# A change to a kernel

A Trainium2 kernel in Tile. Each change is traced through the code before it is run; then its result is given, and at the end why.

## The inputs

From the reference program:

~~~python
D_MODEL = 2048
BATCH = 1
SEQ = 256
DEPTH = 2
CHUNK = 64
N_A = DEPTH // 2
N_B = DEPTH - N_A
GDN_HEADS = 16
GDN_DK = 128
GDN_DV = 128
GDN_CONV = 4
GDN_QK_DIM = GDN_HEADS * GDN_DK
GDN_V_DIM = GDN_HEADS * GDN_DV
GDN_IN_DIM = 2 * GDN_QK_DIM + 2 * GDN_V_DIM + 2 * GDN_HEADS
DIFF_HEADS = 8
DIFF_DH = 128
DIFF_QK_DIM = DIFF_HEADS * 2 * DIFF_DH
DIFF_V_DIM = DIFF_HEADS * 2 * DIFF_DH
Q_BLOCK = 128
D_FF = 5632
FFN_CONV = 3
EPS = 1e-6
kernel_name = 'yoco_gdn_diffattn_convffn_trunk'
_drawn_inputs = setup_inputs
def setup_inputs(seed: int = 0) -> dict:
    key = jax.random.key(seed)
    ks = jax.random.split(key, 24)
    f32 = jnp.float32
    def dense(k, shape, fan_in):
        return jax.random.normal(k, shape, f32) * (fan_in ** -0.5)
    def gain(k, shape):
        return 1.0 + 0.02 * jax.random.normal(k, shape, f32)
    dt = jnp.exp(jax.random.uniform(ks[9], (N_A, GDN_HEADS), f32, math.log(1e-3), math.log(1e-1)))
    return {
        'x': jax.random.normal(ks[0], (BATCH, SEQ, D_MODEL), f32),
        'norm_mix_pre': gain(ks[1], (DEPTH, D_MODEL)),
        'norm_mix_post': gain(ks[2], (DEPTH, D_MODEL)),
        'norm_ffn_pre': gain(ks[3], (DEPTH, D_MODEL)),
        'norm_ffn_post': gain(ks[4], (DEPTH, D_MODEL)),
        'gdn_w_in': dense(ks[5], (N_A, D_MODEL, GDN_IN_DIM), D_MODEL),
        'gdn_conv_w': dense(ks[6], (N_A, GDN_CONV, 2 * GDN_QK_DIM + GDN_V_DIM), GDN_CONV),
        'gdn_a_log': jnp.log(jax.random.uniform(ks[7], (N_A, GDN_HEADS), f32, 1.0, 16.0)),
        'gdn_dt_bias': dt + jnp.log(-jnp.expm1(-dt)),
        'gdn_norm_w': gain(ks[8], (N_A, GDN_DV)),
        'gdn_w_out': dense(ks[10], (N_A, GDN_V_DIM, D_MODEL), GDN_V_DIM),
        'kv_norm_w': gain(ks[11], (D_MODEL,)),
        'w_kv': dense(ks[12], (D_MODEL, DIFF_QK_DIM + DIFF_V_DIM), D_MODEL),
        'diff_w_q': dense(ks[13], (N_B, D_MODEL, DIFF_QK_DIM), D_MODEL),
        'diff_lq1': 0.1 * jax.random.normal(ks[14], (N_B, DIFF_DH), f32),
        'diff_lk1': 0.1 * jax.random.normal(ks[15], (N_B, DIFF_DH), f32),
        'diff_lq2': 0.1 * jax.random.normal(ks[16], (N_B, DIFF_DH), f32),
        'diff_lk2': 0.1 * jax.random.normal(ks[17], (N_B, DIFF_DH), f32),
        'diff_subln_w': gain(ks[18], (N_B, 2 * DIFF_DH)),
        'diff_w_o': dense(ks[19], (N_B, DIFF_V_DIM, D_MODEL), DIFF_V_DIM),
        'ffn_w_up': dense(ks[20], (DEPTH, D_MODEL, 2 * D_FF), D_MODEL),
        'ffn_conv_w': dense(ks[21], (DEPTH, FFN_CONV, D_FF), FFN_CONV),
        'ffn_conv_b': 0.01 * jax.random.normal(ks[22], (DEPTH, D_FF), f32),
        'ffn_w_down': dense(ks[23], (DEPTH, D_FF, D_MODEL), D_FF),
    }
def setup_inputs(seed=0):
    import zlib
    import numpy as np
    out = dict(_drawn_inputs(seed))
    spreads = {}
    factors = {'norm_ffn_post': 3.147,
     'kv_norm_w': 13.01,
     'diff_subln_w': 41.512,
     'ffn_conv_b': 6.321,
     'diff_lq1': 2.889,
     'diff_lk1': 2.897}
    for name, (base, spread) in spreads.items():
        noise = np.random.default_rng([zlib.crc32(name.encode()), seed]).standard_normal(out[name].shape)
        drawn = base * np.exp(spread * noise) if base else spread * noise
        out[name] = __import__('jax').numpy.asarray(drawn.astype(out[name].dtype))
    for name, factor in factors.items():
        out[name] = (out[name] * factor).astype(out[name].dtype)
    return out
~~~

## The kernel

This version passes the check below.

~~~python
import math
import numpy as np
import concourse.bass as bass
import concourse.tile as tile
from concourse import mybir
F32 = mybir.dt.float32
BF16 = mybir.dt.bfloat16
F32R = mybir.dt.float32r
AF = mybir.ActivationFunctionType
ALU = mybir.AluOpType
AX = mybir.AxisListType
P = 128
D = 2048
S = 256
KD = D // P
NH = 16
DFF = 5632
NF = DFF // P
AH = 8
EPS = 1e-6
RAW, HI, LO = 4, 4, 4
LAG = 1
AHEAD = 5
FLIP = 3
WARM = 8
EARLY = 8
SIDE = 2
WP_AFTER = 7
UM_LAG, BACK_AT, MERGE_AT = 11, 31, 17
NEG = -1.0e30
LAMBDA_INIT = 0.8 - 0.6 * math.exp(-0.3)
PSUM = bass.MemoryType.PSUM
DRAM = bass.MemoryType.DRAM
def trunk(tc, a, out):
    nc = tc.nc
    with (
        tc.tile_pool(name="const", bufs=1) as cst,
        tc.tile_pool(name="stream", bufs=1) as stp,
        tc.tile_pool(name="big", bufs=15) as bigp,
        tc.tile_pool(name="res", bufs=1) as resp,
        tc.tile_pool(name="tmp", bufs=2) as tmp,
        tc.tile_pool(name="mm", bufs=4, space=PSUM) as mmp,
        tc.tile_pool(name="ax", bufs=4, space=PSUM) as axp,
        tc.tile_pool(name="scr", bufs=1, space=DRAM) as scr,
    ):
        Trunk(nc, tc, a, out, cst, stp, bigp, resp, tmp, mmp, axp, scr).run()
class Lazy:
    def __init__(self, trunk, name):
        self.trunk, self.name, self.tiles = trunk, name, {}
    def __getitem__(self, i):
        if i not in self.tiles:
            self.tiles[i] = self.trunk.q(f"{self.name}_{i}")
        return self.tiles[i]
class Split:
    def __init__(self, trunk, nk, name):
        self.trunk, self.name, self.nk, self.tiles = trunk, name, nk, {}
    def both(self, k):
        i = k // 4
        if i not in self.tiles:
            self.tiles[i] = self.trunk.q(f"{self.name}_{i}", F32R)
        b = (k % 4) * 512
        return self.tiles[i][:, b:b + 512]
    def hi(self, k):
        return self.both(k)[:, 0:256]
    def lo(self, k):
        return self.both(k)[:, 256:512]
    def lhs(self, k, tt):
        x = self.both(k)
        return x[:, tt * P:(tt + 1) * P], x[:, 256 + tt * P:256 + (tt + 1) * P]
class Trunk:
    def __init__(self, nc, tc, a, out, cst, stp, bigp, resp, tmp, mmp, axp, scr):
        self.nc, self.tc, self.a, self.out = nc, tc, a, out
        self.cst, self.stp, self.bigp, self.resp, self.tmp = cst, stp, bigp, resp, tmp
        self.mmp, self.axp, self.scr = mmp, axp, scr
        self.due, self.ahead = [], []
    def q(self, name, dtype=F32):
        return self.bigp.tile([P, 2048], dtype, tag="R", name=name)
    def qs(self, n, name, dtype=F32):
        return [self.q(f"{name}_{i}", dtype) for i in range(n)]
    def split(self, nk, name):
        return Split(self, nk, name)
    def ax(self, name):
        return self.axp.tile([P, 512], F32, tag="ax", name=name)
    def mm(self, name):
        return self.mmp.tile([P, 512], F32, tag="mm", name=name)
    def t(self, shape, name, tag, bufs=2, dtype=F32):
        return self.tmp.tile(shape, dtype, tag=tag, name=name, bufs=bufs)
    def constants(self):
        nc, cst, a = self.nc, self.cst, self.a
        self.ident = cst.tile([P, P], F32, name="ident")
        self.ones = cst.tile([P, P], F32, name="ones")
        nc.gpsimd.memset(self.ones, 1.0)
        nc.gpsimd.memset(self.ident, 0.0)
        nc.gpsimd.affine_select(
            out=self.ident, in_=self.ident, compare_op=ALU.not_equal, fill=1.0,
            base=0, pattern=[[-1, P]], channel_multiplier=1,
        )
        self.nhalf = cst.tile([P, 32], F32, name="nhalf")
        nc.gpsimd.memset(self.nhalf, -0.5)
        self.amask = cst.tile([P, S], F32, name="amask")
        nc.gpsimd.memset(self.amask, 0.0)
        nc.gpsimd.memset(self.amask[0:64, 192:256], NEG)
        def load(name, shape):
            x = cst.tile(shape, F32, name=f"c_{name}")
            nc.sync.dma_start(x, a[name])
            return x
        self.c = {
            "cols": load("cols", [P, 6, KD]),
        }
    def constants_rest(self):
        nc, cst, a = self.nc, self.cst, self.a
        def load(name, shape):
            x = cst.tile(shape, F32, name=f"c_{name}")
            nc.sync.dma_start(x, a[name])
            return x
        self.c |= {
            "gconv": load("gconv", [P, 48, 4]),
            "fconv": load("fconv", [P, 2, NF, 4]),
            "gates": load("gates", [P, 4]),
        }
        lam4 = self.t([P, 4, P], "lam4", "xx", bufs=3)
        nc.sync.dma_start(lam4, a["lams"].partition_broadcast(P))
        self.lam = cst.tile([P, 1], F32, name="lam")
        pr = self.t([P, 2, P], "lampr", "c256")
        nc.vector.tensor_tensor(pr, lam4[:, 0:4:2, :], lam4[:, 1:4:2, :], op=ALU.mult)
        sm = self.t([P, 2], "lamsm", "sm2")
        nc.vector.tensor_reduce(sm, pr, axis=AX.X, op=ALU.add)
        ex = self.t([P, 2], "lamex", "sm2")
        nc.scalar.activation(ex, sm, AF.Exp)
        nc.vector.tensor_tensor(self.lam, ex[:, 0:1], ex[:, 1:2], op=ALU.subtract)
        nc.vector.tensor_scalar(self.lam, self.lam, LAMBDA_INIT, None, op0=ALU.add)
        self.subw = cst.tile([P, 2], F32, name="subw")
        nc.vector.tensor_scalar(self.subw, self.c["gates"][:, 2:4], 1.0 - LAMBDA_INIT, None, op0=ALU.mult)
    def rsqrt(self, dst, src, scale):
        nc = self.nc
        n = dst.free_size()
        nc.gpsimd.tensor_scalar(dst, src, scale, EPS, op0=ALU.mult, op1=ALU.add)
        nc.gpsimd.tensor_tensor(dst, dst, self.nhalf[:, :n], op=ALU.pow)
    def after_halves(self, n, fn):
        self.due.append([n, fn])
    def raw(self, src, name):
        raw = self.stp.tile([P, 1024], F32, tag="raw", bufs=RAW, name=f"raw_{name}")
        if src is not None:
            self.nc.sync.dma_start(raw, src)
        return raw
    def half(self, src, name, apart=False):
        nc = self.nc
        for d in self.due:
            d[0] -= 1
            if d[0] < 0:
                d[1]()
        self.due = [d for d in self.due if d[0] >= 0]
        cut = 2 if self.ahead else 1
        raw = self.ahead.pop(0) if self.ahead else self.raw(src, name)
        if apart:
            x = self.q(f"held_{name}", F32R)
            hi, lo = x[:, 0:1024], x[:, 1024:2048]
        else:
            hi = self.stp.tile([P, 1024], F32R, tag="hi", bufs=HI, name=f"hi_{name}")
            lo = self.stp.tile([P, 1024], F32R, tag="lo", bufs=LO, name=f"lo_{name}")
        for i in range(cut):
            c = slice(i * 1024 // cut, (i + 1) * 1024 // cut)
            nc.scalar.copy(hi[:, c], raw[:, c])
            nc.vector.tensor_tensor(lo[:, c], raw[:, c], hi[:, c].bitcast(F32), op=ALU.subtract)
        return hi, lo
    def wstat(self, srcs, xT, name, early=0):
        ps = [self.mm(f"ps_{name}_{i}") for i in range(len(srcs))]
        for hf in range(2):
            parts = [self.half(src[hf], f"{name}_{i}_{hf}") for i, src in enumerate(srcs)]
            ks = range(hf * 8, hf * 8 + 8)
            self.wstat_half(ps, parts, list(range(hf * 8, hf * 8 + 8)), xT, early)
        return ps
    def wstat_half(self, ps, parts, ks, xT, early):
        nc = self.nc
        def high(k, i, tt=None):
            x, to = xT.both(k), ps[i]
            if tt is not None:
                x, to = (y.rearrange("p (a t) -> p a t", a=2)[:, :, tt * P:(tt + 1) * P] for y in (x, to))
            nc.tensor.matmul(to, parts[i][0][:, k % 8 * P:(k % 8 + 1) * P], x, start=(k == 0 and tt != 1), stop=False)
        def low(k, i):
            nc.tensor.matmul(ps[i][:, 256:512], parts[i][1][:, k % 8 * P:(k % 8 + 1) * P], xT.hi(k), start=False, stop=(k == KD - 1))
        each = [(k, i) for k in ks for i in range(len(ps))]
        ahead = [x for x in each if x[0] < early]
        for tt in range(2):
            for k, i in ahead:
                high(k, i, tt)
        for x in ahead:
            low(*x)
        rest = each[len(ahead):]
        for j in range(0, len(rest), 2):
            for x in rest[j:j + 2]:
                high(*x)
            for x in rest[j:j + 2]:
                low(*x)
    def wstats(self, srcs, xT, first, name):
        for o in self.wstat([srcs[i] for i in range(first)], xT, f"{name}_f", EARLY):
            yield o
        for i in range(first, srcs.shape[0]):
            yield self.wstat([srcs[i]], xT, f"{name}_{i}")[0]
    def add_halves(self, dst, ps, name, rows=slice(0, P), scaled=True):
        nc = self.nc
        c = self.t([P, S], f"c_{name}", "c256")
        nc.scalar.copy(c[rows], ps[rows, 256:512])
        nc.vector.tensor_tensor(dst, ps[rows, 0:256], c[rows], op=ALU.add)
        if scaled:
            nc.vector.tensor_tensor(dst, dst, self.rb[rows], op=ALU.mult)
    def xstat(self, src, nk, xT, evac, name, ahead=0):
        for nb in range(4):
            ps = [self.mm(f"ps_{name}_{nb}_{tt}") for tt in range(2)]
            n = nk // 2
            late = ahead if nb == 3 else 0
            held = []
            for kg in range(n):
                held.append((kg, self.half(src[nb, kg], f"{name}_{nb}_{kg}", apart=kg >= n - min(late, 4))))
                if kg < n - late:
                    for tt in range(2):
                        self.xstat_piece(ps[tt], xT, tt, held, nk)
                    held = []
            if not late or self.last:
                for tt in range(2):
                    self.xstat_piece(ps[tt], xT, tt, held, nk)
                    evac(nb, tt, ps[tt])
                continue
            self.xstat_piece(ps[0], xT, 0, held, nk)
            evac(nb, 0, ps[0])
            with self.tc.manual_schedule(engines={mybir.EngineType.PE}):
                self.xstat_piece(ps[1], xT, 1, held[:FLIP], nk)
                self.enter_first()
                self.xstat_piece(ps[1], xT, 1, held[FLIP:], nk)
            evac(nb, 1, ps[1])
    def xstat_piece(self, ps, xT, tt, held, nk):
        nc = self.nc
        for kg, (hi, lo) in held:
            for kk in range(2):
                k = kg * 2 + kk
                w = slice(kk * 512, (kk + 1) * 512)
                xh, xl = xT.lhs(k, tt)
                nc.tensor.matmul(ps, xh, hi[:, w], start=(k == 0), stop=False)
                nc.tensor.matmul(ps, xh, lo[:, w], start=False, stop=False)
                nc.tensor.matmul(ps, xl, hi[:, w], start=False, stop=(k == nk - 1))
    def square(self, tt, q):
        junk = self.t([P, 512], "jk", "junk", dtype=BF16)
        self.nc.scalar.activation(junk, self.h[:, tt, q * 512:(q + 1) * 512], AF.Square, accum_out=self.ssh[:, tt, q:q + 1])
    def flip(self, ps, at, k, tt):
        self.nc.tensor.transpose(ps[:, at:at + P], self.h[:, tt, k * P:(k + 1) * P], self.ident)
    def in_order(self):
        E = mybir.EngineType
        return self.tc.manual_schedule(engines={E.PE, E.DVE, E.Activation})
    def pair(self, name):
        return [self.ax(f"{name}_{i}") for i in range(2)]
    def enter_first(self):
        wi, xT, name, keep = self.entry
        with self.in_order():
            self.update(0, 0, 512)
            self.update(0, 512, 512)
            ps = self.pair(f"t0_{name}")
            for k in range(EARLY):
                self.flip(ps[k % 2], k // 2 * P, k, 0)
            for k in range(EARLY):
                self.put(xT, k, ps[k % 2][:, k // 2 * P:(k // 2 + 1) * P], wi, 0)
            if keep is not None:
                for i in range(2):
                    self.keep_half(keep, ps, i, 0)
            self.update(0, 1024, 512)
            self.update(0, 1536, 512)
    def keep_half(self, keep, ps, i, tt):
        dst = keep[0].rearrange("p (k i t) -> p k i t", i=2, t=S)[:, :, i, tt * P:(tt + 1) * P]
        self.nc.scalar.copy(dst, ps[i].rearrange("p (k t) -> p k t", t=P))
    def enter(self):
        nc = self.nc
        wi, xT, name, keep = self.entry
        split = EARLY if self.rp[0] is not None else 0
        with self.in_order():
            quads, sq = {}, list(range(8))
            def first(i):
                if i < 4 and i * 4 >= split:
                    quads[i] = self.pair(f"tr_{name}_{i}")
                    for j in range(4):
                        self.flip(quads[i][j % 2], j // 2 * S, i * 4 + j, 0)
            first(split // 4)
            self.update(1, 0, 256)
            for i in range(4):
                if i * 4 < split and i % 2 == 0:
                    ps = self.pair(f"t1_{name}_{i}")
                for e in range(2):
                    c = i * 512 + (e + 1) * 256
                    if c == 1536 and self.rp[0] is not None:
                        self.weigh(3, 1)
                    if c < D:
                        self.update(1, c, 256)
                    for j in (2 * e, 2 * e + 1):
                        k = i * 4 + j
                        if k < split:
                            self.flip(ps[k % 2], k // 2 * P, k, 1)
                        else:
                            self.flip(quads[i][j % 2], j // 2 * S + P, k, 1)
                    for j in (2 * e, 2 * e + 1):
                        k = i * 4 + j
                        if k < split:
                            self.put(xT, k, ps[k % 2][:, k // 2 * P:(k // 2 + 1) * P], wi, 1)
                        else:
                            self.put(xT, k, quads[i][j % 2][:, j // 2 * S:(j // 2 + 1) * S], wi)
                    if e == 0 and i * 4 >= split:
                        first(i + 1)
                    if split and (i >= 2 or e == 1):
                        self.square(*divmod(sq.pop(0), 4))
                if keep is not None:
                    for j in range(2):
                        if i * 4 >= split:
                            dst = keep[i // 2][:, i % 2 * 1024:(i % 2 + 1) * 1024].rearrange("p (k i t) -> p k i t", i=2, t=S)
                            nc.scalar.copy(dst[:, :, j, :], quads[i][j].rearrange("p (k t) -> p k t", t=S))
                        elif i * 4 + 4 == split:
                            self.keep_half(keep, ps, j, 1)
            for x in sq:
                self.square(*divmod(x, 4))
        self.r = self.t([P, 2], f"r_{name}", "rr")
        s1 = self.t([P, 2], f"s1_{name}", "sm1", bufs=4)
        nc.vector.tensor_reduce(s1, self.ssh, axis=AX.X, op=ALU.add)
        self.rsqrt(self.r, s1, 1.0 / D)
        pb = self.ax(f"rb_{name}")
        for tt in range(2):
            dg = self.t([P, P], f"dg_{name}{tt}", "jd")
            nc.vector.tensor_scalar(dg, self.ident, self.r[:, tt:tt + 1], None, op0=ALU.mult)
            nc.tensor.matmul(pb[:, tt * P:(tt + 1) * P], self.ones, dg, start=True, stop=True)
        self.rb = self.t([P, S], f"rb_{name}", "rb", bufs=1)
        nc.vector.tensor_copy(self.rb, pb[:, 0:256])
    def put(self, xT, k, src, wi, tt=None):
        nc = self.nc
        w = self.c["cols"][:, wi, k:k + 1]
        hi, lo = xT.hi(k), xT.lo(k)
        if tt is not None:
            hi, lo = (x[:, tt * P:(tt + 1) * P] for x in (hi, lo))
        nc.scalar.activation(hi, src, AF.Copy, scale=w)
        nc.vector.scalar_tensor_tensor(lo, src, w, hi.bitcast(F32), op0=ALU.mult, op1=ALU.subtract)
    def begin_post(self, which, name):
        self.mw = self.qs(2, f"mw_{name}")
        self.wp = self.q(f"wp_{name}")
        self.after_halves(WP_AFTER, lambda wp=self.wp: self.nc.sync.dma_start(wp, self.a["post"][which:which + 1, :].partition_broadcast(P)))
        self.ssp = self.t([P, 2, 4], f"ssp_{name}", "ss8")
    def evac_post(self, nb, tt, ps):
        nc = self.nc
        junk = self.t([P, 512], f"jp_{nb}_{tt}", "junk", dtype=BF16)
        nc.scalar.activation(junk, ps, AF.Square, accum_out=self.ssp[:, tt, nb:nb + 1])
        if nb == 3:
            s1 = self.t([P, 1], f"q1_{tt}", "sm1", bufs=4)
            nc.vector.tensor_reduce(s1, self.ssp[:, tt, :], axis=AX.X, op=ALU.add)
            self.rp[tt] = self.t([P, 1], f"qr_{tt}", "sm1b", bufs=4)
            self.rsqrt(self.rp[tt], s1, 1.0 / D)
        self.weigh = lambda nb, tt, ps=ps: nc.vector.tensor_tensor(
            self.mw[tt][:, nb * 512:(nb + 1) * 512], ps, self.wp[:, nb * 512:(nb + 1) * 512], op=ALU.mult)
        if nb < 3 or tt == 0 or self.last:
            self.weigh(nb, tt)
        if nb == 3 and tt == 0:
            self.ssh = self.t([P, 2, 4], "ssh", "ss8")
            if self.last:
                for q in range(4):
                    self.update(0, q * 512, 512)
    def update(self, tt, c, n):
        if self.rp[tt] is not None:
            sl = slice(c, c + n)
            return self.nc.vector.scalar_tensor_tensor(self.h[:, tt, sl], self.mw[tt][:, sl], self.rp[tt], self.h[:, tt, sl], op0=ALU.mult, op1=ALU.add)
    def gdn(self):
        nc, a = self.nc, self.a
        self.constants()
        self.rp = [None, None]
        self.ssh = self.t([P, 2, 4], "ssh", "ss8")
        xT = self.split(KD, "xT_in")
        first = [a["w_in"][64], a["w_in"][16], a["w_in"][0]]
        def load(q):
            sl = slice(q * 512, (q + 1) * 512)
            for tt in range(2):
                nc.sync.dma_start(self.h[:, tt, sl], a["x"][tt * P:(tt + 1) * P, sl])
        warm = self.mm("warm")
        for _ in range(WARM):
            nc.tensor.matmul(warm[:, 0:P], self.ones, self.ones, start=True, stop=True)
        self.ahead = [self.raw(None, f"first{i}") for i in range(3)]
        for i in range(2):
            load(i)
            for src, raw in zip(first, self.ahead):
                c = slice(i * 512, (i + 1) * 512)
                nc.sync.dma_start(raw[:, c], src[0][:, c])
        load(2)
        load(3)
        self.entry = (0, xT, "in", None)
        self.enter()
        self.constants_rest()
        gate, *qk = self.wstat(first, xT, "in")
        ma1 = self.qs(4, "ma1")
        ma2 = self.qs(2, "ma2")
        szt = self.qs(2, "sz")
        MA1 = [ma1[h // 4].rearrange("p (h a i) -> p h a i", h=4, a=2)[:, h % 4] for h in range(NH)]
        MA2 = [ma2[h // 8].rearrange("p (h a i) -> p h a i", h=8, a=2)[:, h % 8] for h in range(NH)]
        SZ = [szt[h // 8][:, (h % 8) * S:(h % 8 + 1) * S] for h in range(NH)]
        beta = self.gates_and_decays(gate, ma1, ma2, szt)
        g = {n: self.cst.tile([P, 2, NH], F32, name=n) for n in ("ssk", "ssq", "cc", "negc", "rbt", "rq")}
        dram = lambda n, shape: self.scr.tile(shape, F32, name=n)
        self.um, self.uc = dram("um_d", [P, 32, 32]), dram("uc_d", [P, 32])
        self.ut, self.un = dram("ut_d", [P, 32, 32]), dram("un_d", [P, 32, 32])
        late = []
        def multiply(h, kq):
            self.products(h, kq, MA1, MA2, g)
            if h % 4 == 3:
                self.after_halves(UM_LAG, lambda: self.units_out(h // 4, ma1, ma2))
        for h in range(NH):
            if h > 0:
                qk = self.wstat([a["w_in"][16 + h]], xT, f"k{h}")
            kq = self.t([P, 2, S], f"kq{h}", "xx", bufs=3)
            self.conv_silu(kq[:, 0, :], qk[0], 16 + h)
            if h > 0:
                qk.append(self.wstat([a["w_in"][h]], xT, f"q{h}")[0])
            self.conv_silu(kq[:, 1, :], qk[1], h)
            late.append((h, kq))
            if len(late) > LAG:
                multiply(*late.pop(0))
        for x in late:
            multiply(*x)
        cc, negc, rb, rq = g["cc"], g["negc"], g["rbt"], g["rq"]
        nc.vector.tensor_scalar(cc, g["ssk"], EPS, None, op0=ALU.add)
        nc.vector.reciprocal(cc, cc)
        nc.vector.tensor_tensor(cc, cc, beta, op=ALU.mult)
        nc.vector.tensor_scalar(negc, cc, -1.0, None, op0=ALU.mult)
        t128 = self.qs(2, "t128")
        T128 = [t.rearrange("p (h i) -> p h i", h=NH) for t in t128]
        units = self.q("units")
        pt = self.ax("cT_ps")
        nc.tensor.transpose(pt[0:32, 0:P], cc.rearrange("p a h -> p (a h)"), self.ident)
        cT = self.t([32, P], "cT", "jq")
        nc.vector.tensor_copy(cT, pt[0:32, 0:P])
        def scales():
            for p in range(2):
                nc.sync.dma_start(
                    self.uc[p * 64:(p + 1) * 64].rearrange("(b h) i -> h b i", b=4),
                    cT[p * NH:(p + 1) * NH].rearrange("h (b i) -> h b i", b=4))
        def eliminate():
            self.back = self.eliminate(cT, T128, units)
            fl = lambda x: x.rearrange("p a h -> p (a h)")
            self.rsqrt(fl(rb), fl(g["ssk"]), 1.0)
            nc.gpsimd.tensor_tensor(rb, rb, beta, op=ALU.mult)
            self.rsqrt(fl(rq), fl(g["ssq"]), 1.0)
            nc.gpsimd.tensor_scalar(rq, rq, P ** -0.5, None, op0=ALU.mult)
        self.after_halves(UM_LAG, scales)
        self.after_halves(UM_LAG + 2, eliminate)
        self.after_halves(BACK_AT, lambda: self.back[0]())
        self.after_halves(BACK_AT + 2, lambda: self.back[1]())
        oT = self.split(KD, "oT_gdn")
        late, heads, n = [], [], 0
        for kind, h in [("z", h) for h in range(NH)] + [("v", h) for h in range(NH)]:
            if n == MERGE_AT:
                self.merge(ma1, ma2, cc, T128, units)
            n += 1
            ps = self.wstat([a["w_in"][(48 if kind == "z" else 32) + h]], xT, f"{kind}{h}")[0]
            if kind == "z":
                s = self.t([P, S], f"zs{h}", "s256")
                self.add_halves(s, ps, f"z{h}")
                nc.scalar.activation(SZ[h], s, AF.Silu)
            else:
                vT = self.t([P, S], f"vT{h}", "vT", bufs=3)
                self.conv_silu(vT, ps, 32 + h)
                late.append((h, vT))
            while n > MERGE_AT and len(late) > 1:
                heads.append(self.head(*late.pop(0), MA1, MA2, T128, negc, rb, rq))
                if len(heads) > 1:
                    self.head_end(*heads.pop(0), SZ, oT)
        heads.append(self.head(*late.pop(0), MA1, MA2, T128, negc, rb, rq))
        for i, x in enumerate(heads):
            self.after_halves(1 + 2 * i, lambda x=x: self.head_end(*x, SZ, oT))
        self.begin_post(0, "gdn")
        self.entry = (1, self.split(KD, "xT_f0"), "f0", None)
        self.xstat(a["w_out"], KD, oT, self.evac_post, "wo", ahead=AHEAD)
    def products(self, h, kq, MA1, MA2, g):
        nc = self.nc
        m1, m2 = MA1[h], MA2[h]
        p1 = self.ax(f"p1_{h}")
        nc.tensor.matmul(p1, kq[:, 0, 0:P], kq.rearrange("p a t -> p (a t)"), start=True, stop=True)
        p2 = self.ax(f"p2_{h}")
        nc.tensor.matmul(p2[:, 0:256], kq[:, 0, P:S], kq[:, :, P:S], start=True, stop=True)
        for p in range(2):
            qt = p2[:, 256 + p * P:256 + (p + 1) * P]
            nc.tensor.transpose(qt, kq[:, 1, p * P:(p + 1) * P], self.ident)
            junk = self.t([P, P], f"jq{h}{p}", "jq")
            nc.scalar.activation(junk, qt, AF.Square, accum_out=g["ssq"][:, p, h:h + 1])
        for p, pp in ((0, p1), (1, p2)):
            junk = self.t([P, P], f"jd{h}", "jd")
            nc.vector.scalar_tensor_tensor(junk, pp[:, 0:P], 1.0, self.ident, op0=ALU.mult, op1=ALU.mult, accum_out=g["ssk"][:, p, h:h + 1])
        nc.vector.tensor_tensor(m1[:, 0, :], p1[:, 0:256], m1[:, 1, :], op=ALU.mult)
        nc.vector.tensor_tensor(m1[:, 1, :], p1[:, 256:512], m1[:, 1, :], op=ALU.mult)
        nc.vector.tensor_tensor(m2[:, 0, :], p2[:, 0:128], m2[:, 1, :], op=ALU.mult)
        nc.vector.tensor_tensor(m2[:, 1, :], p2[:, 128:256], m2[:, 1, :], op=ALU.mult)
    def conv_silu(self, dst, ps, ct):
        nc = self.nc
        s = self.t([P, S], f"s{ct}", "s256")
        self.add_halves(s, ps, f"qkv{ct}")
        w = self.c["gconv"]
        y = self.t([P, S], f"y{ct}", "y256")
        nc.scalar.activation(y, s, AF.Copy, scale=w[:, ct, 3:4])
        for j in (1, 2, 3):
            nc.vector.scalar_tensor_tensor(y[:, j:S], s[:, 0:S - j], w[:, ct, 3 - j:4 - j], y[:, j:S], op0=ALU.mult, op1=ALU.add)
        nc.scalar.activation(dst, y, AF.Silu)
    def gates_and_decays(self, ps, ma1, ma2, szt):
        nc = self.nc
        s = self.t([P, S], "ba_s", "s256")
        self.add_halves(s[0:64], ps, "ba", slice(0, 64))
        after, upto = szt[0][:, 1024:1152], szt[0][:, 1152:1280]
        nc.gpsimd.affine_select(
            out=after, in_=self.ones, compare_op=ALU.is_gt, fill=0.0,
            base=0, pattern=[[-1, P]], channel_multiplier=1,
        )
        nc.gpsimd.affine_select(
            out=upto, in_=self.ones, compare_op=ALU.is_ge, fill=0.0,
            base=0, pattern=[[1, P]], channel_multiplier=-1,
        )
        w1, w2, ee, z = (szt[0][:, i * S:(i + 1) * S] for i in range(4))
        bg = self.t([P, S], "ba_bg", "y256")
        nc.gpsimd.memset(bg, 0.0)
        B = slice(0, 16)
        nc.scalar.activation(bg[B], s[B], AF.Exp, scale=-1.0)
        nc.vector.tensor_scalar(bg[B], bg[B], 1.0, None, op0=ALU.add)
        nc.vector.reciprocal(bg[B], bg[B])
        A = slice(32, 48)
        g = self.c["gates"]
        xa = self.t([P, S], "ba_xa", "vT", bufs=3)
        nA = self.t([P, 1], "ba_nA", "sm1", bufs=4)
        nc.vector.tensor_scalar(xa[A], s[A], g[A, 0:1], None, op0=ALU.add)
        nc.vector.tensor_scalar(w1[A], xa[A], -1.0, None, op0=ALU.mult)
        nc.vector.tensor_tensor(w1[A], w1[A], xa[A], op=ALU.min)
        nc.scalar.activation(ee[A], w1[A], AF.Exp)
        nc.scalar.activation(nA[A], g[A, 1:2], AF.Exp)
        nc.vector.tensor_scalar(w1[A], ee[A], 1.0, None, op0=ALU.add)
        nc.scalar.activation(w2[A], w1[A], AF.Ln)
        nc.vector.tensor_scalar(w1[A], w1[A], -1.0, None, op0=ALU.add)
        nc.vector.tensor_scalar(z[A], w1[A], 0.0, None, op0=ALU.is_equal)
        nc.vector.tensor_tensor(w1[A], w1[A], z[A], op=ALU.add)
        nc.vector.tensor_tensor(w2[A], w2[A], z[A], op=ALU.add)
        nc.vector.reciprocal(w1[A], w1[A])
        nc.vector.tensor_tensor(w2[A], w2[A], w1[A], op=ALU.mult)
        nc.vector.tensor_tensor(w2[A], w2[A], ee[A], op=ALU.mult)
        nc.vector.scalar_tensor_tensor(w2[A], xa[A], 0.0, w2[A], op0=ALU.max, op1=ALU.add)
        nc.vector.tensor_scalar(bg[A], w2[A], nA[A], -1.0, op0=ALU.mult, op1=ALU.mult)
        pt = self.ax("bgT_ps")
        for p in range(2):
            nc.tensor.transpose(pt[:, p * 64:(p + 1) * 64], bg[0:64, p * P:(p + 1) * P], self.ident[0:64, 0:64])
        bgT = self.cst.tile([P, 2, 64], F32, name="bgT")
        nc.vector.tensor_copy(bgT, pt[:, 0:128].rearrange("p (a c) -> p a c", a=2))
        sfx = self.t([P, NH], "sfx", "sfx", bufs=1)
        for q in range(4):
            hs = slice(q * 4, (q + 1) * 4)
            gm = []
            for p in range(2):
                o = (q % 2) * 1024 + p * 512
                m = szt[1][:, o:o + 512].rearrange("p (h i) -> p h i", h=4)
                nc.vector.tensor_tensor(
                    m, upto.unsqueeze(1).to_broadcast([P, 4, P]),
                    bgT[:, p, 32 + q * 4:36 + q * 4].unsqueeze(2).to_broadcast([P, 4, P]), op=ALU.mult)
                gm.append(m)
            d1 = self.ax(f"d1_{q}")
            nc.tensor.matmul(d1, after, gm[0], start=True, stop=True)
            d2 = self.ax(f"d2_{q}")
            nc.tensor.matmul(d2, after, gm[1], start=True, stop=True)
            d3 = self.ax(f"d3_{q}")
            nc.tensor.matmul(d3, self.ones, gm[1], start=True, stop=True)
            v = lambda x: x.rearrange("p (h i) -> p h i", h=4)
            nc.vector.tensor_copy(sfx[:, hs], v(d1)[:, :, P - 1])
            m1 = ma1[q].rearrange("p (h a i) -> p h a i", h=4, a=2)[:, :, 1, :]
            m2 = ma2[q // 2].rearrange("p (h a i) -> p h a i", h=8, a=2)[:, (q % 2) * 4:(q % 2) * 4 + 4, 1, :]
            nc.scalar.activation(m1[:, :, 0:P], v(d1), AF.Exp)
            nc.scalar.activation(m2, v(d2), AF.Exp)
            for j in range(4):
                h = q * 4 + j
                nc.scalar.activation(m1[:, j, P:S], d3[:, j * P:(j + 1) * P], AF.Exp, bias=sfx[:, h:h + 1])
            for m in (m1[:, :, 0:P], m2):
                nc.gpsimd.affine_select(out=m, in_=m, compare_op=ALU.is_ge, fill=0.0, base=0, pattern=[[0, 4], [1, P]], channel_multiplier=-1)
        return bgT[:, :, 0:NH]
    def units_out(self, grp, ma1, ma2):
        for p, ms in ((0, ma1), (1, ma2)):
            n = NH // len(ms)
            m = ms[grp * 4 // n].rearrange("p (h a i) -> p h a i", h=n, a=2)
            h0 = grp * 4 % n
            for b in range(4):
                bs = slice(b * 32, (b + 1) * 32)
                u = (p * 4 + b) * NH + grp * 4
                self.nc.sync.dma_start(self.um[u:u + 4].rearrange("h j i -> j h i"), m[bs, h0:h0 + 4, 0, bs])
    def eliminate(self, cT, T128, room):
        nc, um, uc, ut, un = self.nc, self.um, self.uc, self.ut, self.un
        for t in T128:
            nc.gpsimd.memset(t, 0.0)
        m = room[:, 0:1024].rearrange("p (j i) -> p j i", j=32)
        nc.sync.dma_start(m, um)
        cu = self.t([P, 32], "uc", "uc", bufs=1)
        nc.sync.dma_start(cu, uc)
        tu = room[:, 1024:2048].rearrange("p (j i) -> p j i", j=32)
        nc.gpsimd.memset(tu, 0.0)
        nc.gpsimd.memset(tu.rearrange("p i c -> p (i c)")[:, 0:1024:33], 1.0)
        nc.gpsimd.tensor_tensor(m, m, cu.unsqueeze(1).to_broadcast([P, 32, 32]), op=ALU.mult)
        for k in range(31):
            n, w = 31 - k, k + 1
            pr = self.t([P, n, w], f"pr{k}", "junk")
            nc.gpsimd.tensor_tensor(
                pr, m[:, k, k + 1:32].unsqueeze(2).to_broadcast([P, n, w]),
                tu[:, k, 0:w].unsqueeze(1).to_broadcast([P, n, w]), op=ALU.mult)
            nc.gpsimd.tensor_tensor(tu[:, k + 1:32, 0:w], tu[:, k + 1:32, 0:w], pr, op=ALU.subtract)
        nc.gpsimd.tensor_copy(m, tu.rearrange("p i c -> p c i"))
        def there():
            nc.sync.dma_start(ut, m)
            nc.sync.dma_start(un, tu)
        def back():
            for p in range(2):
                for b in range(4):
                    u = slice((p * 4 + b) * NH, (p * 4 + b + 1) * NH)
                    bs = slice(b * 32, (b + 1) * 32)
                    nc.sync.dma_start(T128[p][bs, :, bs], ut[u].rearrange("h c i -> c h i"))
                    if b < 3:
                        o = (b * 32 + 64) % 128
                        nc.sync.dma_start(T128[p][bs, :, o:o + 32], un[u].rearrange("h i c -> i h c"))
        return there, back
    def merge(self, ma1, ma2, cc, T128, room):
        nc = self.nc
        def mt(p, h):
            ms = (ma1, ma2)[p]
            n = NH // len(ms)
            return ms[h // n].rearrange("p (h a i) -> p h a i", h=n, a=2)[:, h % n, 0, :]
        for p in range(2):
            t = T128[p]
            w1 = self.ax(f"iw{p}").rearrange("p (h i) -> p h i", h=NH)
            w2 = self.ax(f"ix{p}").rearrange("p (h i) -> p h i", h=NH)
            ws = room[:, p * 512:(p + 1) * 512].rearrange("p (h i) -> p h i", h=NH)
            A, B = (slice(0, 32), slice(64, 96)), (slice(32, 64), slice(96, 128))
            for a, b, o in ((A[0], B[0], 64), (A[1], B[1], 0)):
                for h in range(NH):
                    nc.tensor.matmul(w1[b, h, :], mt(p, h)[a, b], t[a, h, o:o + 32], start=True, stop=True)
            for b in B:
                nc.vector.tensor_tensor(ws[b], w1[b], cc[b, p, :].unsqueeze(2).to_broadcast([32, NH, 32]), op=ALU.mult)
            for a, b in zip(A, B):
                for h in range(NH):
                    nc.tensor.matmul(w2[a, h, :], ws[b, h, :], t[b, h, b], start=True, stop=True)
            for h in range(NH):
                nc.tensor.matmul(w2[B[0], h, :], t[B[0], h, B[0]], ws[B[0], h, :], start=True, stop=True)
            for a, b in zip(A, B):
                nc.vector.tensor_scalar(t[a, :, b], w2[a], -1.0, None, op0=ALU.mult)
            nc.vector.tensor_scalar(t[B[0], :, 64:96], w2[B[0]], -1.0, None, op0=ALU.mult)
            nc.gpsimd.memset(t[A[1], :, 0:32], 0.0)
        a, b = slice(0, 64), slice(64, 128)
        for p in range(2):
            t = T128[p]
            for i in range(2):
                hs = slice(i * 8, (i + 1) * 8)
                w = self.ax(f"iy{p}{i}").rearrange("p (h i) -> p h i", h=8)
                ws = room[:, 1024 + i * 512:1536 + i * 512].rearrange("p (h i) -> p h i", h=8)
                for h in range(8):
                    nc.tensor.matmul(w[b, h, :], mt(p, i * 8 + h)[a, b], t[a, i * 8 + h, b], start=True, stop=True)
                nc.vector.tensor_tensor(ws[b], w[b], cc[b, p, hs].unsqueeze(2).to_broadcast([64, 8, 64]), op=ALU.mult)
                for h in range(8):
                    nc.tensor.matmul(w[a, h, :], ws[b, h, :], t[b, i * 8 + h, b], start=True, stop=True)
                nc.vector.tensor_scalar(t[a, hs, b], w[a], -1.0, None, op0=ALU.mult)
    def head(self, h, vT, MA1, MA2, T128, negc, rb, rq):
        nc = self.nc
        px = self.ax(f"px{h}")
        c = [px[:, i * P:(i + 1) * P] for i in range(4)]
        vs = self.t([P, 2, P], f"vs{h}", "vs")
        x = self.t([P, 2, P], f"x{h}", "xx", bufs=3)
        for p in range(2):
            nc.tensor.transpose(c[p], vT[:, p * P:(p + 1) * P], self.ident)
        for p in range(2):
            nc.vector.tensor_scalar(vs[:, p, :], c[p], rb[:, p, h:h + 1], None, op0=ALU.mult)
        nc.tensor.matmul(c[2], T128[0][:, h, :], vs[:, 0, :], start=True, stop=True)
        nc.scalar.copy(x[:, 0, :], c[2])
        nc.tensor.matmul(c[3], MA1[h][:, 0, P:S], x[:, 0, :], start=True, stop=True)
        nc.vector.scalar_tensor_tensor(vs[:, 1, :], c[3], negc[:, 1, h:h + 1], vs[:, 1, :], op0=ALU.mult, op1=ALU.add)
        nc.tensor.matmul(c[2], T128[1][:, h, :], vs[:, 1, :], start=True, stop=True)
        nc.scalar.copy(x[:, 1, :], c[2])
        po = px[:, 0:S].rearrange("p (a d) -> p a d", a=2)
        nc.tensor.matmul(po[:, 0, :], MA1[h][:, 1, 0:P], x[:, 0, :], start=True, stop=True)
        nc.tensor.matmul(po[:, 1, :], MA1[h][:, 1, P:S], x[:, 0, :], start=True, stop=False)
        nc.tensor.matmul(po[:, 1, :], MA2[h][:, 1, :], x[:, 1, :], start=False, stop=True)
        ss = self.t([P, 2], f"os{h}", "os2", bufs=4)
        ro = self.t([P, 2], f"or{h}", "or2", bufs=4)
        on = self.t([P, 2, P], f"on{h}", "on")
        for p in range(2):
            nc.scalar.activation(on[:, p, :], po[:, p, :], AF.Square, scale=rq[:, p, h:h + 1], accum_out=ss[:, p:p + 1])
        self.rsqrt(ro, ss, 1.0 / P)
        nc.gpsimd.tensor_tensor(ro, ro, rq[:, :, h], op=ALU.mult)
        return h, px, po, on, ro
    def head_end(self, h, px, po, on, ro, SZ, oT):
        nc = self.nc
        for p in range(2):
            nc.vector.tensor_scalar(on[:, p, :], po[:, p, :], ro[:, p:p + 1], None, op0=ALU.mult)
        for p in range(2):
            nc.tensor.transpose(px[:, 256 + p * P:256 + (p + 1) * P], on[:, p, :], self.ident)
        of = self.t([P, S], f"of{h}", "of")
        nc.vector.scalar_tensor_tensor(of, px[:, 256:512], self.c["cols"][:, 4, 0:1], SZ[h], op0=ALU.mult, op1=ALU.mult)
        nc.scalar.copy(oT.hi(h), of)
        nc.vector.tensor_tensor(oT.lo(h), of, oT.hi(h).bitcast(F32), op=ALU.subtract)
    def ffn(self, l):
        nc, a = self.nc, self.a
        xT = self.entry[1]
        self.enter()
        w = self.c["fconv"]
        hT = self.split(NF, f"hT{l}")
        tiles = self.wstats(a[f"w_up{l}"], xT, SIDE, f"up{l}")
        for f in range(NF):
            s = self.t([P, S], f"gs{l}_{f}", "s256")
            self.add_halves(s, next(tiles), f"g{l}_{f}")
            y = self.t([P, S], f"gy{l}_{f}", "y256")
            nc.vector.tensor_scalar(y, s, w[:, l, f, 2:3], w[:, l, f, 3:4], op0=ALU.mult, op1=ALU.add)
            for j in (1, 2):
                nc.vector.scalar_tensor_tensor(y[:, j:S], s[:, 0:S - j], w[:, l, f, 2 - j:3 - j], y[:, j:S], op0=ALU.mult, op1=ALU.add)
            nc.scalar.activation(y, y, AF.Silu)
            u = self.t([P, S], f"u{l}_{f}", "vT", bufs=3)
            self.add_halves(u, next(tiles), f"u{l}_{f}")
            nc.vector.tensor_tensor(u, u, y, op=ALU.mult)
            nc.scalar.copy(hT.hi(f), u)
            nc.vector.tensor_tensor(hT.lo(f), u, hT.hi(f).bitcast(F32), op=ALU.subtract)
        self.begin_post(1 + 2 * l, f"f{l}")
        if l == 0:
            self.entry = (2, self.split(KD, "xT_q"), "at", Lazy(self, "hT_kv"))
        self.xstat(a[f"w_dn{l}"], NF, hT, self.evac_post, f"d{l}", ahead=AHEAD)
    def attention(self):
        nc, a = self.nc, self.a
        wi, xq, name, hT = self.entry
        self.enter()
        kqt = self.qs(4, "kqT")
        kq = [kqt[c // 4][:, (c % 4) * 512:(c % 4 + 1) * 512].rearrange("p (a t) -> p a t", a=2) for c in range(2 * AH)]
        for c, ps in enumerate(self.wstats(a["w_q"], xq, SIDE, "aq")):
            self.add_halves(kq[c][:, 1, :], ps, f"aq{c}")
        xkv = self.split(KD, "xT_kv")
        for k in range(KD):
            self.put(xkv, k, hT[k // 8][:, (k % 8) * S:(k % 8 + 1) * S], 5)
        at = self.qs(2, "aT")
        aT = [at[h // 4][:, (h % 4) * 384:(h % 4 + 1) * 384] for h in range(AH)]
        for c, ps in enumerate(self.wstats(a["w_k"], xkv, 1, "ak")):
            self.add_halves(kq[c][:, 0, :], ps, f"ak{c}")
            if c % 2 == 1:
                self.after_halves(2, lambda h=c // 2: self.weights_of(h, kq, aT[h]))
        vt = self.qs(2, "va")
        oT = self.split(KD, "oT_at")
        r = self.r
        def evac_v(nb, tt, ps):
            nc.vector.tensor_scalar(vt[tt][:, nb * 512:(nb + 1) * 512], ps, r[:, tt:tt + 1], None, op0=ALU.mult)
            if tt == 1:
                for h in (2 * nb, 2 * nb + 1):
                    self.attend(h, vt, aT[h], oT)
        self.xstat(a["w_v"], KD, xkv, evac_v, "av")
        self.begin_post(2, "at")
        self.entry = (3, self.split(KD, "xT_f1"), "f1", None)
        self.xstat(a["w_o"], KD, oT, self.evac_post, "ao", ahead=AHEAD)
    def weights_of(self, h, kq, aT):
        nc = self.nc
        parts = (slice(0, P), slice(P, 384))
        pm, rs = [], self.t([P, 2, 2], f"rs{h}", "rs4")
        for m in range(2):
            c = 2 * h + m
            ps = self.ax(f"sc{c}")
            nc.tensor.matmul(ps[:, 0:P], kq[c][:, 1, 0:P], kq[c][:, 0, 0:P], start=True, stop=True)
            nc.tensor.matmul(ps[:, P:384], kq[c][:, 1, P:S], kq[c][:, 0, :], start=True, stop=True)
            s = self.t([P, 384], f"sm{c}", "vs")
            for sl, mask in ((parts[0], self.amask[:, P:S]), (parts[1], self.amask)):
                nc.vector.scalar_tensor_tensor(s[:, sl], ps[:, sl], P ** -0.5, mask, op0=ALU.mult, op1=ALU.add)
            mx = self.t([P, 2], f"mx{c}", "mx2")
            pr = self.t([P, 384], f"pr{c}", "xx", bufs=3)
            for i, sl in enumerate(parts):
                nc.vector.tensor_reduce(mx[:, i:i + 1], s[:, sl], axis=AX.X, op=ALU.max, negate=True)
            for i, sl in enumerate(parts):
                nc.scalar.activation(pr[:, sl], s[:, sl], AF.Exp, bias=mx[:, i:i + 1], accum_out=rs[:, m, i:i + 1])
            pm.append(pr)
        nc.vector.reciprocal(rs, rs)
        nc.vector.tensor_scalar(rs[:, 1, :], rs[:, 1, :], self.lam, None, op0=ALU.mult)
        pt = self.ax(f"at{h}")
        for i, sl in enumerate(parts):
            nc.vector.tensor_scalar(pm[1][:, sl], pm[1][:, sl], rs[:, 1, i:i + 1], None, op0=ALU.mult)
            nc.vector.scalar_tensor_tensor(pm[0][:, sl], pm[0][:, sl], rs[:, 0, i:i + 1], pm[1][:, sl], op0=ALU.mult, op1=ALU.subtract)
        for j in range(3):
            nc.tensor.transpose(pt[:, j * P:(j + 1) * P], pm[0][:, j * P:(j + 1) * P], self.ident)
        nc.scalar.copy(aT, pt[:, 0:384])
    def attend(self, h, vt, aT, oT):
        nc = self.nc
        es = slice(h * 256, (h + 1) * 256)
        po = self.ax(f"po{h}").rearrange("p (t e) -> p t e", t=2)
        nc.tensor.matmul(po[:, 0, :], aT[:, 0:P], vt[0][:, es], start=True, stop=True)
        nc.tensor.matmul(po[:, 1, :], aT[:, P:S], vt[0][:, es], start=True, stop=False)
        nc.tensor.matmul(po[:, 1, :], aT[:, S:384], vt[1][:, es], start=False, stop=True)
        ss = self.t([P, 2], f"as{h}", "os2", bufs=4)
        ro = self.t([P, 2], f"ar{h}", "or2", bufs=4)
        on = self.t([P, 2, 256], f"aon{h}", "on")
        for tt in range(2):
            nc.scalar.activation(on[:, tt, :], po[:, tt, :], AF.Square, accum_out=ss[:, tt:tt + 1])
        self.rsqrt(ro, ss, 1.0 / 256)
        self.after_halves(3, lambda: self.attend_end(h, po, on, ro, oT))
    def attend_end(self, h, po, on, ro, oT):
        nc = self.nc
        for tt in range(2):
            nc.vector.tensor_scalar(on[:, tt, :], po[:, tt, :], ro[:, tt:tt + 1], None, op0=ALU.mult)
        pt = self.ax(f"aot{h}")
        for e in range(2):
            for tt in range(2):
                b = e * 256 + tt * P
                nc.tensor.transpose(pt[:, b:b + P], on[:, tt, e * P:(e + 1) * P], self.ident)
        for e in range(2):
            k = 2 * h + e
            w = self.subw[:, e:e + 1]
            hi, lo = oT.hi(k), oT.lo(k)
            nc.scalar.activation(hi, pt[:, e * 256:(e + 1) * 256], AF.Copy, scale=w)
            nc.vector.scalar_tensor_tensor(lo, pt[:, e * 256:(e + 1) * 256], w, hi.bitcast(F32), op0=ALU.mult, op1=ALU.subtract)
    def run(self):
        nc = self.nc
        self.last = False
        self.h = self.resp.tile([P, 2, D], F32, name="h")
        self.gdn()
        self.ffn(0)
        self.attention()
        self.last = True
        self.ffn(1)
        for tt in range(2):
            for q in range(4):
                if tt == 1:
                    self.update(1, q * 512, 512)
                sl = slice(q * 512, (q + 1) * 512)
                nc.sync.dma_start(self.out[tt * P:(tt + 1) * P, sl], self.h[:, tt, sl])
def _w_stationary(w):
    c = w.shape[1] // P
    return np.ascontiguousarray(w.reshape(2, 8, P, c, P).transpose(3, 0, 2, 1, 4)).reshape(c, 2, P, 1024)
def _x_stationary(w):
    k = w.shape[0] // 256
    return np.ascontiguousarray(w.reshape(k, 2, P, 4, 512).transpose(3, 0, 2, 1, 4)).reshape(4, k, P, 1024)
def _columns(w):
    return w.reshape(-1, P).T
def _layout(i):
    f = np.float32
    w_in = np.zeros((D, 65 * P), f)
    w_in[:, :8192] = i["gdn_w_in"][0][:, :8192]
    w_in[:, 8192:8208] = i["gdn_w_in"][0][:, 8192:8208]
    w_in[:, 8224:8240] = i["gdn_w_in"][0][:, 8208:8224]
    cols = np.zeros((P, 6, KD), f)
    for n, w in enumerate((i["norm_mix_pre"][0], i["norm_ffn_pre"][0], i["norm_mix_pre"][1], i["norm_ffn_pre"][1])):
        cols[:, n] = _columns(w)
    cols[:, 4, 0] = i["gdn_norm_w"][0]
    cols[:, 5] = _columns(i["kv_norm_w"])
    gates = np.zeros((P, 4), f)
    gates[32:48, 0] = i["gdn_dt_bias"][0]
    gates[32:48, 1] = i["gdn_a_log"][0]
    gates[:, 2:4] = _columns(i["diff_subln_w"][0])
    fconv = np.zeros((P, 2, NF, 4), f)
    for n in range(2):
        for j in range(3):
            fconv[:, n, :, j] = _columns(i["ffn_conv_w"][n, j])
        fconv[:, n, :, 3] = _columns(i["ffn_conv_b"][n])
    a = {
        "x": i["x"][0],
        "cols": cols,
        "gconv": i["gdn_conv_w"][0].reshape(4, 48, P).transpose(2, 1, 0),
        "fconv": fconv,
        "gates": gates,
        "lams": np.stack([i["diff_lq1"][0], i["diff_lk1"][0], i["diff_lq2"][0], i["diff_lk2"][0]])[None],
        "post": np.stack([i["norm_mix_post"][0], i["norm_ffn_post"][0], i["norm_mix_post"][1], i["norm_ffn_post"][1]]),
        "w_in": _w_stationary(w_in),
        "w_out": _x_stationary(i["gdn_w_out"][0]),
        "w_k": _w_stationary(i["w_kv"][:, :D]),
        "w_v": _x_stationary(i["w_kv"][:, D:]),
        "w_q": _w_stationary(i["diff_w_q"][0]),
        "w_o": _x_stationary(i["diff_w_o"][0]),
    }
    for n in range(2):
        up = i["ffn_w_up"][n].reshape(D, 2, NF, P).transpose(0, 2, 1, 3).reshape(D, 2 * DFF)
        a[f"w_up{n}"] = _w_stationary(up)
        a[f"w_dn{n}"] = _x_stationary(i["ffn_w_down"][n])
    return {k: np.ascontiguousarray(v) for k, v in a.items()}
def build(arrays):
    import concourse.bacc as bacc
    nc = bacc.Bacc("TRN2", target_bir_lowering=False, num_devices=1, dynamic_dma_scratch_size=1024)
    aps = {
        n: nc.dram_tensor(f"in_{n}", v.shape, mybir.dt.from_np(v.dtype), kind="ExternalInput").ap()
        for n, v in arrays.items()
    }
    out = nc.dram_tensor("out_0", (S, D), F32, kind="ExternalOutput").ap()
    with tile.TileContext(nc, schedule_with_timeline_sim=True) as tc, tc.manual_schedule(engines={mybir.EngineType.SP}):
        trunk(tc, aps, out)
    return nc
def kernel(**inputs):
    from concourse.bass_utils import run_bass_kernel_spmd
    arrays = _layout({n: np.asarray(v) for n, v in inputs.items()})
    nc = build(arrays)
    r = run_bass_kernel_spmd(nc, [{f"in_{n}": v for n, v in arrays.items()}], core_ids=[0])
    return r.results[0]["out_0"].reshape(1, S, D)
~~~

## The check

Each version is built for the chip and then run in the instruction-level simulator with its race detector on. The run must end, and the outputs must be finite and agree with the reference within bounds. A version can fail by a data race, a semaphore race, a deadlock, NaN or inf, wrong values, a read of memory that it has not written, or a refusal by the build. The simulator fills memory that was never written with NaN and refuses most reads of bytes that still belong to an earlier tile. Tile gives a tile its slot at its first write; tiles of one tag take their slots in the order in which the code first writes them, while other ready work may be reordered; a deadlock over slots is found when the kernel is built.

## Change 1, to the kernel above

~~~diff
--- before.py
+++ after.py
@@ -500,11 +500,7 @@
         nc = self.nc
         s = self.t([P, S], "ba_s", "s256")
         self.add_halves(s[0:64], ps, "ba", slice(0, 64))
-        after, upto = szt[0][:, 1024:1152], szt[0][:, 1152:1280]
-        nc.gpsimd.affine_select(
-            out=after, in_=self.ones, compare_op=ALU.is_gt, fill=0.0,
-            base=0, pattern=[[-1, P]], channel_multiplier=1,
-        )
+        upto = szt[0][:, 1152:1280]
         nc.gpsimd.affine_select(
             out=upto, in_=self.ones, compare_op=ALU.is_ge, fill=0.0,
             base=0, pattern=[[1, P]], channel_multiplier=-1,
@@ -541,32 +537,33 @@
             nc.tensor.transpose(pt[:, p * 64:(p + 1) * 64], bg[0:64, p * P:(p + 1) * P], self.ident[0:64, 0:64])
         bgT = self.cst.tile([P, 2, 64], F32, name="bgT")
         nc.vector.tensor_copy(bgT, pt[:, 0:128].rearrange("p (a c) -> p a c", a=2))
-        sfx = self.t([P, NH], "sfx", "sfx", bufs=1)
+        gs = [bgT[:, p, 32:64] for p in range(2)]
+        row = self.ax("G_row")
+        nc.tensor.matmul(row[0:32, 0:P], gs[0], upto, start=True, stop=True)
+        nc.tensor.matmul(row[0:32, P:S], gs[0], self.ones, start=True, stop=False)
+        nc.tensor.matmul(row[0:32, P:S], gs[1], upto, start=False, stop=True)
+        rowS = self.t([32, S], "G_rowS", "c256")
+        nc.vector.tensor_copy(rowS, row[0:32, 0:S])
+        col = self.ax("G_col")
+        for p in range(2):
+            nc.tensor.transpose(col[:, p * 32:(p + 1) * 32], rowS[:, p * P:(p + 1) * P], self.ident[0:32, 0:32])
+        nG = self.t([P, 64], "nG", "sfx", bufs=1)
+        nc.vector.tensor_scalar(nG, col[:, 0:64], -1.0, None, op0=ALU.mult)
+        gd = self.scr.tile([1, NH * S], F32, name="G_d")
+        nc.gpsimd.dma_start(gd.rearrange("o (h i) -> (o h) i", h=NH), rowS[0:NH])
         for q in range(4):
-            hs = slice(q * 4, (q + 1) * 4)
-            gm = []
-            for p in range(2):
-                o = (q % 2) * 1024 + p * 512
-                m = szt[1][:, o:o + 512].rearrange("p (h i) -> p h i", h=4)
-                nc.vector.tensor_tensor(
-                    m, upto.unsqueeze(1).to_broadcast([P, 4, P]),
-                    bgT[:, p, 32 + q * 4:36 + q * 4].unsqueeze(2).to_broadcast([P, 4, P]), op=ALU.mult)
-                gm.append(m)
-            d1 = self.ax(f"d1_{q}")
-            nc.tensor.matmul(d1, after, gm[0], start=True, stop=True)
-            d2 = self.ax(f"d2_{q}")
-            nc.tensor.matmul(d2, after, gm[1], start=True, stop=True)
-            d3 = self.ax(f"d3_{q}")
-            nc.tensor.matmul(d3, self.ones, gm[1], start=True, stop=True)
-            v = lambda x: x.rearrange("p (h i) -> p h i", h=4)
-            nc.vector.tensor_copy(sfx[:, hs], v(d1)[:, :, P - 1])
+            G = szt[q // 2][:, (q % 2) * 1024:(q % 2 + 1) * 1024]
+            nc.gpsimd.dma_start(G, gd[0:1, q * 1024:(q + 1) * 1024].partition_broadcast(P))
+        for q in range(4):
+            G = szt[q // 2][:, (q % 2) * 1024:(q % 2 + 1) * 1024].rearrange("p (h i) -> p h i", h=4)
             m1 = ma1[q].rearrange("p (h a i) -> p h a i", h=4, a=2)[:, :, 1, :]
             m2 = ma2[q // 2].rearrange("p (h a i) -> p h a i", h=8, a=2)[:, (q % 2) * 4:(q % 2) * 4 + 4, 1, :]
-            nc.scalar.activation(m1[:, :, 0:P], v(d1), AF.Exp)
-            nc.scalar.activation(m2, v(d2), AF.Exp)
             for j in range(4):
                 h = q * 4 + j
-                nc.scalar.activation(m1[:, j, P:S], d3[:, j * P:(j + 1) * P], AF.Exp, bias=sfx[:, h:h + 1])
+                nc.gpsimd.tensor_scalar(m1[:, j, :], G[:, j, :], nG[:, h:h + 1], 0.0, op0=ALU.add, op1=ALU.min)
+                nc.gpsimd.tensor_scalar(m2[:, j, :], G[:, j, P:S], nG[:, 32 + h:33 + h], 0.0, op0=ALU.add, op1=ALU.min)
+            nc.scalar.activation(m1, m1, AF.Exp)
+            nc.scalar.activation(m2, m2, AF.Exp)
             for m in (m1[:, :, 0:P], m2):
                 nc.gpsimd.affine_select(out=m, in_=m, compare_op=ALU.is_ge, fill=0.0, base=0, pattern=[[0, 4], [1, P]], channel_multiplier=-1)
         return bgT[:, :, 0:NH]
~~~

### Trace

1. Hunks in order. The first hunk drops `after` and its affine_select; `upto` stays at `szt[0][:, 1152:1280]`. The second hunk removes `gm`, `d1`, `d2`, `d3` and the old `sfx`. It adds `row` and `col` (two `ax` banks), `rowS` [32,256] in tag `c256`, `nG` [128,64] in tag `sfx`, DRAM tile `gd` [1,4096], five DMAs on the gpsimd queue into `gd` and then `szt`, 32 gpsimd `tensor_scalar` ops, and two in-place Exp activations per q.

2. Is `row` the cumulative sum? `gs[p]` is `bgT[:, p, 32:64]`, shape [128,32], with time on partitions. `upto` keeps 1 where i - t >= 0. The first matmul gives row[c,i] = sum over t<=i of g for i<128. For the second half, `self.ones` with `gs[0]` gives the total of the first block, and `gs[1]` with `upto` adds the running sum. That is G for all 256 positions. Columns 48:64 of `bg` were cleared by `nc.gpsimd.memset(bg, 0.0)`, so rows 16 to 31 are zero, not NaN. All 64 columns of `bgT` are written by the copy.

3. PSUM flags in `row`. The first group, columns 0:128, opens and ends in one matmul. The second `start=True` on columns 128:256 clears the written-bits of the whole bank over quadrant 0, as the Trainium skill's PSUM page says, but not the data. The first group never accumulates again, so nothing is lost. The third matmul finds its bits set and adds. The single copy `nc.vector.tensor_copy(rowS, row[0:32, 0:S])` depends on all three.

4. `col`: the input rowS[:, 0:128] is [32,128], the identity is [32,32] and the output is [128,32] at columns 0:32; then p=1 goes to 32:64. Both are fp32. `nG` reads exactly columns 0:64. Index: nG[t, h] = -G_h(t), nG[t, 32+h] = -G_h(128+t). Uses are `nG[:, h:h+1]` and `nG[:, 32+h:33+h]`; the last h=15 gives column 47, inside 64. The tag `sfx` grows from 64 to 256 bytes per partition, which is small.

5. The DRAM round trip. `gd.rearrange("o (h i) -> (o h) i", h=NH)`: 4096/16 = 256, so the view is [16,256]; the o step 4096 equals 16*256, so the merge is regular. The source `rowS[0:NH]` is [16,256]. The reads are `gd[0:1, q*1024:(q+1)*1024]`, broadcast to [128,1024]; q=0 holds heads 0 to 3, q=3 holds columns 3072:4096, heads 12 to 15. Are the reads ordered behind the write? The DMA page warns that the same queue does not order two DMAs; completion must be waited on. `gd` is a pool tile, so the write and the reads are tracked accesses and a wait is generated. The name `G_d` differs from `um_d`, `uc_d`, `ut_d` and `un_d`.

6. Overwrite of `upto`. For q=1, G is `szt[0][:, 1024:2048]`, which covers 1152:1280. The readers of `upto` are the first and third `row` matmuls. The DMA needs `gd`, which needs `rowS`, which needs those matmuls, and the overlap is itself a tracked WAR. For q=0 it covers w1, w2, ee and z, whose last reader, the tensor_scalar into `bg[A]`, is upstream of `bgT`. q=2 and q=3 fill `szt[1]`, both halves. Every byte of both tiles used as G is written on all 128 partitions.

7. Descriptors on the gpsimd queue. `dynamic_dma_scratch_size=1024` is a small carveout, and the printed kernel had no gpsimd DMA before. Does it hold? A 128-partition transfer takes 9 descriptors per side per engine on the DMA page; at 16 bytes that is 144 bytes per ring. Four of them make 576 bytes, plus about two descriptors (32 bytes) for the write to `gd`, about 608. If the 1024 bytes are per partition with one ring per engine, all five fit. How the builder divides this number is not printed, so this stays a residual risk of a refusal rather than a finding.

8. The exponent. For q=0, j=0: m1[t, i] = min(G_0(i) - G_0(t), 0) over 256 columns, for p=0 rows t. Since g = -exp(a)*softplus is negative, G falls, so for i >= t the value is at most 0 and the clamp changes nothing. For i < t the positive difference becomes 0, Exp gives 1, and the retained affine_select zeroes it. Columns 128:256 always have i > t and need no mask. m2 uses `G[:, j, P:S]` with the second block's nG, and its mask is kept. No overflow is possible. The old values were sums over t<s<=i of g, the same quantity, and the old d3 plus `sfx` bias also equals G(i) - G(t).

9. Does cancellation matter? G may reach some hundreds for the strongest head, where one fp32 ulp is about 3e-5, so a decay factor may be off by that relative amount. The diagonal is exact, since both operands copy the same `rowS` bits. Typical heads lie near tens, with errors of a few 1e-6. The check's bounds are not printed; this is a small possible loss.

10. Operands. `nc.gpsimd.tensor_scalar` reads G and nG in SBUF and writes ma1/ma2 in SBUF; no PSUM reaches gpsimd. The scalar is a [P,1] pointer with an immediate 0.0; shapes are 256 to 256 and 128 to 128. The activations `m1` [128,4,256] and `m2` [128,4,128] run in place with the same view on both sides. The gpsimd affine_select after Exp and the Exp after the gpsimd writes cross engines and are tracked dependencies.

11. Slots. The `ax` load falls from twelve tiles to two. `rowS` sits in `c256` with two buffers and is released after the transposes and one DMA; later `add_halves` tiles wait only for that. First writes of tag `R` run szt[0], szt[1], ma1[0], ma2[0], ma1[1], as before; 4 + 4 + 2 + 2 = 12 of 15. The gpsimd DMAs wait on DVE and PE work that needs nothing later from Pool, so no cycle forms. The ordered SP stream gains nothing.

12. Weighing. No certain fault appears. The riskiest new access is the broadcast read of `gd` into `szt[0]` over `upto`; the dependency through `nc.vector.tensor_copy(rowS, row[0:32, 0:S])` and the tracked `gd` tile closes it. Remaining doubts are the gpsimd descriptor space (H) and the rounding of step 9 (F). The forecast is a pass.

Verdict before the run: it passes the check (chance of passing: 77 in 100).

### Result

The version passed the check. It also gave the right result on a Trainium2 chip.

## Why change 1 passed

A near version produced NaN or inf:

~~~text
NonfiniteError: dt.float32@sz_0_391_set+1024:[[2048, 128], [1, 256]]_acted has 2631 nonfinite elements, 8.0291748046875%
~~~

From that version to this one:

~~~diff
--- before.py
+++ after.py
@@ -540,13 +540,12 @@
         gs = [bgT[:, p, 32:64] for p in range(2)]
         row = self.ax("G_row")
-        col = self.ax("G_col")
         nc.tensor.matmul(row[0:32, 0:P], gs[0], upto, start=True, stop=True)
         nc.tensor.matmul(row[0:32, P:S], gs[0], self.ones, start=True, stop=False)
         nc.tensor.matmul(row[0:32, P:S], gs[1], upto, start=False, stop=True)
-        nc.tensor.matmul(col[:, 0:32], upto, gs[0], start=True, stop=True)
-        nc.tensor.matmul(col[:, 32:64], self.ones, gs[0], start=True, stop=False)
-        nc.tensor.matmul(col[:, 32:64], upto, gs[1], start=False, stop=True)
         rowS = self.t([32, S], "G_rowS", "c256")
         nc.vector.tensor_copy(rowS, row[0:32, 0:S])
+        col = self.ax("G_col")
+        for p in range(2):
+            nc.tensor.transpose(col[:, p * 32:(p + 1) * 32], rowS[:, p * P:(p + 1) * P], self.ident[0:32, 0:32])
         nG = self.t([P, 64], "nG", "sfx", bufs=1)
         nc.vector.tensor_scalar(nG, col[:, 0:64], -1.0, None, op0=ALU.mult)
@@ -562,6 +561,8 @@
             for j in range(4):
                 h = q * 4 + j
-                nc.scalar.activation(m1[:, j, :], G[:, j, :], AF.Exp, bias=nG[:, h:h + 1])
-                nc.scalar.activation(m2[:, j, :], G[:, j, P:S], AF.Exp, bias=nG[:, 32 + h:33 + h])
+                nc.gpsimd.tensor_scalar(m1[:, j, :], G[:, j, :], nG[:, h:h + 1], 0.0, op0=ALU.add, op1=ALU.min)
+                nc.gpsimd.tensor_scalar(m2[:, j, :], G[:, j, P:S], nG[:, 32 + h:33 + h], 0.0, op0=ALU.add, op1=ALU.min)
+            nc.scalar.activation(m1, m1, AF.Exp)
+            nc.scalar.activation(m2, m2, AF.Exp)
             for m in (m1[:, :, 0:P], m2):
                 nc.gpsimd.affine_select(out=m, in_=m, compare_op=ALU.is_ge, fill=0.0, base=0, pattern=[[0, 4], [1, P]], channel_multiplier=-1)
~~~

It could most easily have broken at the decay exponent. `G[:, j, :]` holds one head's running log decay, and adding `nG` subtracts its value at the row's own time. Above the diagonal the difference is at most 0. For i < t it is positive and can be large.

The line `nc.gpsimd.tensor_scalar(m1[:, j, :], G[:, j, :], nG[:, h:h + 1], 0.0, op0=ALU.add, op1=ALU.min)` caps it at 0, so Exp never exceeds 1 before `affine_select` zeroes the i < t part.

The near version fed `G[:, j, :]` straight into `AF.Exp` with `bias=nG[:, h:h + 1]`. Its message names the source tile `sz_0`, offset 1024, 256 columns. Counted in elements, like the step of 2048, that is likely q=1, j=0, head 4. 2631 of 128*256 = 32768 is the printed 8.03%. It is also less than the 8128 cells with i < t in a 128 by 128 block, as overflow of fp32 Exp there would give.

The rule comes from the message: a nonfinite result of an activation on the way is refused, even where a later select would discard it. The old `d1` sums were never positive, which protected the earlier kernel. The `col` rewrite does not bear on this overflow.

The trace in hindsight. Step 8 decided it: the clamp turns positive differences into 0 before Exp. One false wording, in step 2: "Columns 48:64 of `bg`". `bg` is [128, 256] with channels on partitions, so its partitions 48 to 63 were cleared, and these become columns 48:64 of each half of `bgT`; the conclusion there stands. The other numbers hold on recount: 32 `tensor_scalar` ops, five DMAs, twelve `ax` tiles down to two, 12 of 15 `R` tiles.

Step 7 rested on an unprinted division of the descriptor scratch, and step 9 on unprinted bounds. The pass settles both for this build and these inputs, and the chip run agrees.

To carry over. When summed masked terms are replaced by a difference of cumulative sums fed to Exp, check the sign on the side that is masked afterwards, and find the line that bounds it before the exponential.
